# A change to a kernel

A Trainium2 kernel in raw Bass. Each change is traced through the code before it is run; then its result is given, and at the end why.

## The inputs

From the reference program:

~~~python
D_MODEL = 1024
BATCH = 1
SEQ = 256
DEPTH = 1
DEC_BATCH = 1
DEC_SEQ = 256
PAST_LEN = 128
N_MOD = 6
D_SGU = D_MODEL
CHUNK = 128
SGU_HEADS = D_SGU // 128
SGU_HEAD_DIM = D_SGU // SGU_HEADS
D_POOL = D_MODEL
POOL_WINDOWS = (2, 4, 8, 16)
POOL_GROUPS = len(POOL_WINDOWS)
POOL_GROUP_DIM = D_POOL // POOL_GROUPS
N_BRANCH = 2
D_IN = 2 * D_SGU + D_POOL + N_BRANCH * D_MODEL
N_GROUPS = 4
EXPERTS_PER_GROUP = 8
N_EXPERTS = N_GROUPS * EXPERTS_PER_GROUP
TOP_K = 2
D_EXPERT = D_MODEL // 2
EXPERT_BLOCK = 128
ALPHA = (2.0 * DEPTH) ** 0.25
BETA = (8.0 * DEPTH) ** -0.25
LN_EPS = 1e-5
kernel_name = "hybrid_sgu_pool_hmoe_encoder"
_drawn_inputs = setup_inputs
def setup_inputs(seed: int = 0) -> dict:
    key = jax.random.key(seed)
    ks = jax.random.split(key, 32)
    def nrm(k, shape, scale):
        return jax.random.normal(k, shape, jnp.float32) * scale
    L, D = DEPTH, D_MODEL
    return {
        "x_prompt": nrm(ks[0], (BATCH, SEQ, D), 1.0),
        "x_sample": nrm(ks[1], (DEC_BATCH, DEC_SEQ, D), 1.0),
        "c_prompt": nrm(ks[2], (BATCH, D), 1.0),
        "c_sample": nrm(ks[3], (DEC_BATCH, D), 1.0),
        "w_mod": nrm(ks[4], (L, D, N_MOD * D), 0.5 * D ** -0.5),
        "b_mod": nrm(ks[5], (L, N_MOD * D), 0.01),
        "w_in": nrm(ks[6], (L, D, D_IN), D ** -0.5),
        "b_in": nrm(ks[7], (L, D_IN), 0.01),
        "w_spatial": nrm(ks[8], (L, SGU_HEADS, CHUNK, CHUNK), CHUNK ** -0.5),
        "b_spatial": 1.0 + nrm(ks[9], (L, SGU_HEADS, CHUNK), 0.1),
        "sgu_g": 1.0 + nrm(ks[10], (L, D_SGU), 0.05),
        "sgu_b": nrm(ks[11], (L, D_SGU), 0.01),
        "w_pool": nrm(ks[12], (L, POOL_GROUPS, POOL_GROUP_DIM, POOL_GROUP_DIM), POOL_GROUP_DIM ** -0.5),
        "pool_scale": 1.0 + nrm(ks[13], (L, D_POOL), 0.05),
        "w_branch_a": nrm(ks[14], (L, D_SGU, D), D_SGU ** -0.5),
        "w_branch_b": nrm(ks[15], (L, D_POOL, D), D_POOL ** -0.5),
        "w_out": nrm(ks[16], (L, D, D), BETA * D ** -0.5),
        "ln1_g": 1.0 + nrm(ks[17], (L, D), 0.05),
        "ln1_b": nrm(ks[18], (L, D), 0.01),
        "w_router_group": nrm(ks[19], (L, D, N_GROUPS), D ** -0.5),
        "b_router_group": nrm(ks[20], (L, N_GROUPS), 0.01),
        "w_router_expert": nrm(ks[21], (L, D, N_EXPERTS), D ** -0.5),
        "b_router_expert": nrm(ks[22], (L, N_EXPERTS), 0.01),
        "w_exp_gate": nrm(ks[23], (L, N_EXPERTS, D, D_EXPERT), D ** -0.5),
        "w_exp_up": nrm(ks[24], (L, N_EXPERTS, D, D_EXPERT), D ** -0.5),
        "w_exp_down": nrm(ks[25], (L, N_EXPERTS, D_EXPERT, D), BETA * D_EXPERT ** -0.5),
        "ln2_g": 1.0 + nrm(ks[26], (L, D), 0.05),
        "ln2_b": nrm(ks[27], (L, D), 0.01),
    }
def setup_inputs(seed=0):
    import zlib
    import numpy as np
    out = dict(_drawn_inputs(seed))
    spreads = {}
    factors = {'b_mod': 8.0,
     'b_in': 8.0,
     'b_spatial': 8.0,
     'sgu_g': 22.994,
     'sgu_b': 64.0,
     'pool_scale': 8.0,
     'ln1_b': 5.219,
     'b_router_group': 57.491,
     'b_router_expert': 51.264,
     'ln2_b': 6.241}
    for name, (base, spread) in spreads.items():
        noise = np.random.default_rng([zlib.crc32(name.encode()), seed]).standard_normal(out[name].shape)
        drawn = base * np.exp(spread * noise) if base else spread * noise
        out[name] = __import__('jax').numpy.asarray(drawn.astype(out[name].dtype))
    for name, factor in factors.items():
        out[name] = (out[name] * factor).astype(out[name].dtype)
    return out
~~~

## The kernel

This version passes the check below. Parts that the changes do not touch are left out, as marked.

~~~python
import concourse.bass as bass
from concourse import mybir
from contextlib import ExitStack
from functools import partial
D = 1024
REQ = 2
SEQ = 256
TOK = REQ * SEQ
KC = D // 128
TILES = TOK // 128
HALF = 64
D_IN = 5 * D
NEXP = 32
NGRP = 4
EPG = NEXP // NGRP
DE = D // 2
FC = DE // 128
CAP = 64
ASSIGN = 2 * TOK
FURTHER = ASSIGN // CAP
# ... lines 21 to 26 left out
C_ID, C_LT, C_ONE, C_SEL, C_EDGE, C_IOTA, C_END = 0, 128, 256, 384, 512, 576, 608
# ... lines 28 to 32 left out
def hybrid_encoder(nc, x_prompt, x_sample, c_prompt, c_sample, w_mod, b_mod, w_in, b_in, w_spatial,
# ... lines 34 to 42 left out
    with ctx:
        base = (nc.sbuf_base + 63) // 64 * 64
        def at(name, shape, dt, off):
            return nc.alloc_sbuf_tensor_at(name, shape, dt, offset=base + off)
        def sem(name):
            return ctx.enter_context(nc.semaphore(name))
        K = 1024
        SLOT = 48 * K
        R0 = 3 * SLOT
        S0 = R0 + 16 * K
# ... lines 53 to 79 left out
        ln2_bc = at("ln2_bc", [128, 2, D], f32, 2 * SLOT)
# ... lines 81 to 85 left out
        last_t = at("last_t", [128, TILES, 128], f32, 14 * K)
        squares = at("squares", [128, D], f32, 0)
        fin = at("fin", [128, 9, TILES], f32, S0 + 3200)
        eps_col = at("eps_col", [128, 1], f32, S0 + 3392)
# ... lines 90 to 94 left out
        cst = at("cst", [128, C_END], f32, S0)
        pcol = at("pcol", [128, 64], f32, S0 + 2432)
        mod_t = at("mod_t", [128, 6, KC, REQ], f32, S0 + 2688)
        scale1p = at("scale1p", [128, KC, REQ], f32, S0 + 3072)
        st = at("st", [128, TILES, 2, 6], f32, S0 + 3200)
        mv = at("mv", [128, TILES, 2], f32, S0 + 3392)
        mv2 = at("mv2", [128, TILES, 2], f32, S0 + 3552)
        rs = at("rs", [128, 8, TILES], f32, S0 + 3424)
        modrow = at("modrow", [128, 3, 512], f32, S0 + 3584)
        prow = at("prow", [64, 128], f32, S0 + 9728 + 31232)
        route_w = at("route_w", [128, 2, TILES], f32, S0 + 2432)
        slot_p = at("slot_p", [128, 1], f32, S0 + 2464)
# ... lines 107 to 112 stand in the diff
        n0 = at("n0", [128, NEXP], f32, P0 + 128)
        side = at("side", [128, 2, 4], f32, P0 + 256)
        w_last = at("w_last", [128, TILES], f32, P0 + 288)
        assert P0 + 304 + base <= nc.sbuf_usable_end
        gate2_half = [at(f"gate2_half{r}", [128, 512], f32, o) for r, o in enumerate((T0 + 6144, S0 + 7680))]
# ... lines 118 to 132 left out
        h2_t = [at(f"h2_t{i}", [128, KC, 128], f32, T0 + 24576 + 4096 * i) for i in range(2)]
# ... lines 134 to 156 left out
        slot_of = at("slot_of", [128, NEXP, TILES], f32, S0 + 1536)
        hid_t_x = at("hid_t_x", [128, FC, CAP], f32, T0)
        sg_hid = at("sg_hid", [128, DE], f32, T0 + 36864)
        sel_x = at("sel_x", [128, TILES, 2, CAP], f32r, T0 + 4096)
# ... lines 161 to 164 left out
        B = [ctx.enter_context(nc.psum_tensor(f"bank{i}", [128, 512], f32)) for i in range(8)]
# ... lines 166 to 171 left out
        ident = cst[:, C_ID:C_ID + 128]
# ... lines 173 to 190 left out
        s_ln2 = sem("s_ln2")
# ... lines 192 to 201 left out
        pe_rt = sem("pe_rt")
        pe_lg = sem("pe_lg")
# ... lines 204 to 221 left out
        dve_h2t = sem("dve_h2t")
# ... lines 223 to 253 left out
        pe_sel = sem("pe_sel")
        act_sel = sem("act_sel")
# ... lines 256 to 259 left out
        e_half = sem("e_half")
        e_dn = [sem(f"e_dn{d}") for d in range(2)]
        y_st = [sem(f"y_st{s}") for s in range(3)]
# ... lines 263 to 268 stand in the diff
        pe_go = sem("pe_go")
        pool_go = sem("pool_go")
        dve_g = sem("dve_g")
        dve_gx = sem("dve_gx")
# ... lines 273 to 283 left out
        def parted(engine, name, more):
            parted_at[name] = nc.cur_bb
            engine.br_eq(more, 0, on_true=name + "_plain", on_false=name + "_further")
# ... lines 287 to 322 left out
        def _(sp):
# ... lines 324 to 361 left out
            sp.wait_ge(pe_rt, 2 * TILES)
            load_down(1, 1)
            def next_gate_up(e, s):
                done = sp.value_load(tab[0:1, 1, bass.ds(e - 2, 1)], min_val=0, max_val=16)
                sp.wait_ge(m_sem["gum"], e - 2)
                sp.sem_inc(sp_go, 1)
                sp.wait_ge(x_sem["gum"], done + 1)
                sp.sem_inc(sp_go, 1)
                load_gate_up(e, s)
            def next_down(e, d):
                done = sp.value_load(tab[0:1, 1, bass.ds(e - 1, 1)], min_val=0, max_val=16)
                sp.wait_ge(m_sem["ym"], e - 1)
                sp.sem_inc(sp_go, 1)
                sp.wait_ge(x_sem["ym"], done + 1)
                sp.sem_inc(sp_go, 1)
                load_down(e, d)
            sp.wait_ge(dve_rt, 2)
            for e in range(3, NEXP - 2):
                if e == 3:
                    done = sp.value_load(tab[0:1, 1, 1:2], min_val=0, max_val=16)
                    for first, freed, loaded in ((0, gum_half, e_half), (2, m_sem["gum"], e_gu[0])):
                        sp.wait_ge(freed, 1)
                        sp.sem_inc(sp_go, 1)
                        sp.wait_ge(x_sem["gum"], done + 1)
                        sp.sem_inc(sp_go, 1)
# ... lines 387 to 396 left out
            for i, written, count in ((0, pool_f, 1), (2, f_o, 2), (1, pool_f, 2)):
                sp.wait_ge(written, count)
# ... lines 399 to 401 left out
            last = TILES - 1
            sp.dma_start(y_prompt[0, HALF * last:HALF * last + HALF, :], y_second[last][0:HALF, :]).then_inc(s_out, 16)
            sp.wait_ge(s_out, 32 * TILES)
        @block.gpsimd
        def _(pool):
# ... lines 407 to 423 left out
            pool.dma_start(x_first[:, :], cst[0:1, 0:64]).then_inc(x_st, 16)
            pool.dma_start(wp_raw[:, :, :, :], w_pool[0, :, :, :].rearrange("g (k p) n -> p g k n", p=128)).then_inc(s_wp, 16)
            pool.dma_start(bs_bc[:, :, :].rearrange("p h q -> p (h q)"),
                           b_spatial[0, :, :].rearrange("h q -> (h q)").partition_broadcast(128)).then_inc(s_bs, 16)
            pool.dma_start(wr[:, :, 0:NGRP], w_router_group[0, :, :].rearrange("(p k) n -> p k n", p=128)).then_inc(s_wr, 16)
            pool.dma_start(wr[:, :, NGRP:], w_router_expert[0, :, :].rearrange("(p k) n -> p k n", p=128)).then_inc(s_wr, 16)
            pool.dma_start(br_bc[:, 0:NGRP], b_router_group[0, :].partition_broadcast(128)).then_inc(s_wr, 16)
            pool.dma_start(br_bc[:, NGRP:], b_router_expert[0, :].partition_broadcast(128)).then_inc(s_wr, 16)
            pool.wait_ge(s_param, 80)
            for n in range(8):
# ... lines 434 to 458 left out
                pool.tensor_tensor(part, part, cst[:, c:c + width], ALU.mult).then_inc(pool_win, 1)
            pool.wait_ge(dve_d, 8)
            pool.dma_start(sgu_bc[:, 0, :], sgu_g[0, :].partition_broadcast(128)).then_inc(s_sgu, 16)
            pool.dma_start(sgu_bc[:, 1, :], sgu_b[0, :].partition_broadcast(128)).then_inc(s_sgu, 16)
# ... lines 463 to 478 left out
            pool.dma_start(ln1_bc[:, 0, :], ln1_g[0, :].partition_broadcast(128)).then_inc(s_ln1, 16)
            pool.dma_start(ln1_bc[:, 1, :], ln1_b[0, :].partition_broadcast(128)).then_inc(s_ln1, 16)
            pool.wait_ge(s_rows, 64)
            for r in range(REQ):
                pool.dma_start(gate1_bc[HALF * r:HALF * r + HALF, :],
                               mod_rows_d[0, r, :, :].rearrange("c n -> (c n)").partition_broadcast(HALF)).then_inc(s_gate1, 16)
            pool.wait_ge(pe_blk, NBLK)
            for r in range(REQ):
                pool.dma_start(scale2_bc[HALF * r:HALF * r + HALF, :],
                               mod_rows_d[1, r, :, :].rearrange("c n -> (c n)").partition_broadcast(HALF)).then_inc(s_mod2, 16)
                pool.dma_start(shift2_bc[HALF * r:HALF * r + HALF, :],
                               mod_rows_d[2, r, :, :].rearrange("c n -> (c n)").partition_broadcast(HALF)).then_inc(s_mod2, 16)
            pool.wait_ge(dve_rt, 2)
            def store(y, turn, done, rows):
                row = turn * CAP
                pool.dma_start(round_y[bass.ds(row, rows), 0:512], y[0:rows, :]).then_inc(done, 16)
                pool.dma_start(round_y[bass.ds(row, rows), 512:1024], y[64:64 + rows, :]).then_inc(done, 16)
            def turns_of(e):
                more = pool.value_load(tab[0:1, 0, bass.ds(e, 1)], min_val=0, max_val=7)
                first = pool.value_load(tab[0:1, 1, bass.ds(e, 1)], min_val=0, max_val=FURTHER)
                return more, first
            def further_rounds(e, more, first):
                def store_further(r):
                    turn = pool.snap(e + 1 + first + r)
                    pool.wait_ge(x_sem["yo"], first + r + 2)
                    pool.sem_inc(pool_go, 1)
# ... lines 505 to 509 left out
            def expert(e, s):
                more, first = turns_of(e)
                pool.wait_ge(m_sem["yo"], e + 1)
                pool.indirect_dma_start(round_halves, bass.IndirectOffsetOnAxis(store_row[:, e:e + 1], 0), yout[s][:, :], None,
                                        bounds_check=2 * LAST_ROW - 1, oob_is_err=False).then_inc(y_st[s], 16)
                further_rounds(e, more, first)
# ... lines 516 to 523 left out
            pool.wait_ge(x_st, 32 * allx + 16)
            pool.sem_inc(pool_go, 1)
            for i in range(TILES):
                for j, y in enumerate((y_second, y_first)):
                    pool.indirect_dma_start(y[i][:, :], None, round_y[0:LAST_ROW, :],
                                            bass.IndirectOffsetOnAxis(pos_y[:, 1 - j, i:i + 1], 0),
                                            bounds_check=LAST_ROW - 1, oob_is_err=False).then_inc(f_g[i], 16)
            pool.wait_ge(s_ln2, 32)
            for i in range(2):
                pool.wait_ge(f_m, i + 1)
                pool.tensor_tensor(y_second[i][:, :], y_second[i][:, :], ln2_bc[:, 1, :], ALU.add).then_inc(pool_f, 1)
        @block.tensor
        def _(pe):
            def mm(out, lhsT, rhs, start=True, stop=True):
                return pe.matmul(out, lhsT, rhs, start=start, stop=stop, skip_group_check=True)
            pe.wait_ge(s_param, 80)
            pe.transpose(COL[:, 0:64], prow[0:64, :], ident[0:64, 0:64]).then_inc(pe_pro, 1)
            def mod_unit(src, kc):
# ... lines 542 to 549 stand in the diff
            mod_units0(0, 2)
            for i in range(TILES):
                pe.wait_ge(dve_n, i + 1)
                if i >= 2:
                    pe.wait_ge(act_nt, 2 * (i - 1))
                for kc in range(KC):
                    bank = B[2 * (i % 2) + kc // 4]
# ... lines 557 to 567 stand in the diff
                if freed is not None:
                    pe.wait_ge(freed, count)
                for kc in range(KC):
                    if fresh is not None and kc == KC - 1:
                        pe.wait_ge(fresh[0], KC)
                        pe.wait_ge(fresh[1], KC)
                    mm(Z[i][:, :], w_hi[i][:, kc, :], mov_lo[:, kc, :], start=(kc == 0), stop=False)
                    mm(Z[i][:, :], w_hi[i][:, kc, :], mov_hi[:, kc, :], start=False, stop=False)
                    x = mm(Z[i][:, :], w_lo[i][:, kc, :], mov_hi[:, kc, :], start=False, stop=(kc == KC - 1))
                x.then_inc(pe_blk, 1)
            def transposes(k, zs, trs):
# ... lines 579 to 581 left out
                for c in range(TILES):
                    x = pe.transpose(TR[k][:, 128 * c:128 * c + 128], g32[k][:, 128 * c:128 * c + 128], ident)
# ... lines 584 to 700 left out
            def h2_transposes(i, banks):
# ... lines 702 to 707 left out
                for hb in range(2):
                    for k in range(4):
                        x = pe.transpose(banks[hb][:, 128 * k:128 * k + 128], by_chunk[:, 4 * hb + k, :], ident)
                    x.then_inc(pe_rt, 1)
            def logits(i):
                for kc in range(KC):
                    if kc == 4 and i == TILES - 1:
                        pe.wait_ge(dve_h2t, 1)
                    elif kc % 4 == 0:
# ... lines 717 to 746 stand in the diff
            behind, ahead = request_m[:, 0, :], request_m[:, 1, :]
            def count(first, last, lhsT, src, start=False, stop=False):
                w = last - first + 1
                return mm(B[7][:, NEXP * first:NEXP * (last + 1)], lhsT,
                          both[:, src:src + w, :].rearrange("p i n -> p (i n)"), start=start, stop=stop)
            count(0, 4, nothing, 0, start=True)
            count(0, 3, before, 1)
            for back in range(1, TILES):
                count(back, 3, behind, 1)
                count(0, 3 - back, ahead, 1 + back)
            for i in range(TILES):
                x = count(4, 4, every, 1 + i, stop=(i == TILES - 1))
            x.then_inc(pe_lg, 1)
            for i in range(TILES):
                x = mm(B[6][:, 256:256 + NEXP], first_half, both[:, 1 + i, :], start=(i == 0), stop=(i == TILES - 1))
            x.then_inc(pe_lg, 1)
# ... lines 763 to 788 left out
            def h_transposes(hd, bank, sm):
                pe.sem_inc(pe_go, 1)
# ... lines 791 to 799 left out
            def select_next(e):
                if e == 0:
                    pe.wait_ge(m_sem["sl"], 2)
                    selected_alone(1, B[2], slice(0, 4)).then_inc(m_sem["xs"], 1)
                elif e == 1:
                    pe.wait_ge(dve_h2lo, TILES)
                    pe.wait_ge(m_sem["sl"], 3)
# ... lines 807 to 817 left out
            def pair_begun(n):
                pe.wait_ge(m_sem["sl"], 4 + n // 4)
# ... lines 820 to 824 left out
            def main_transposes(e):
                pe.wait_ge(m_sem["hid"], e + 1)
                h_transposes(sg_hid, B[3], m_sem)
            def main_down(e):
# ... lines 829 to 833 left out
                else:
                    pe.wait_ge(m_sem["yo"], e)
                down(hid_t, d, B[1], range(FC // 2))
                if e == 1:
# ... lines 838 to 848 stand in the diff
                    pe.wait_ge(e_half, 96)
                else:
                    pe.wait_ge(e_gu[s], loaded)
# ... lines 852 to 854 left out
                else:
                    pe.wait_ge(m_sem["xt"], 3 if e == 1 else 5 + 4 * (e // 4))
                    gate_up(partial(columns_of, e), s, B[0], m_sem, halves=(e_gu[s], loaded) if last else None)
                if last:
                    pe.wait_ge(dve_sel, 6)
# ... lines 860 to 867 stand in the diff
                    next_columns(e)
                    main_down(e)
                else:
# ... lines 871 to 885 left out
                if e < 2:
                    more, first = turns_of(e)
                    with pe.If(more > 0):
                        with pe.Fori(0, more) as r:
                            further_round(e, pe.snap(first + r))
            def residual_ahead(e):
                if e == NEXP - 2:
                    pe.wait_ge(act_res, 1)
                if e >= NEXP - 2:
                    before = pe.value_load(tab[0:1, 1, e:e + 1], min_val=0, max_val=FURTHER)
                    pe.wait_ge(x_sem["yo"], before + 1)
                    pe.sem_inc(pe_go, 1)
# ... lines 898 to 901 left out
                    residual(0, 0)
                    residual(0, 1)
            def turns_of(e):
# ... lines 905 to 914 stand in the diff
                pe.wait_ge(x_sem["xr"], turns + 1)
                x_transposes(x_rows_x, B[6]).then_inc(x_sem["xtr"], 1)
            def further_column(kc):
                return x_t_x[:, kc // 4, kc % 4, :]
            def further_gate_up(e, turns):
                pe.wait_ge(x_sem["xt"], turns + 1)
                gate_up(further_column, e % 3, B[4], x_sem)
            def further_transposes(turns):
                pe.wait_ge(x_sem["hid"], turns + 1)
                h_transposes(sg_hid, B[7], x_sem)
            def further_down(e, turns):
# ... lines 926 to 945 stand in the diff
                with pe.If(more > 1):
                    with pe.Fori(1, more) as r:
                        further_round(e, pe.snap(first + r))
                if e >= NEXP - 2:
                    done = pe.value_load(tab[0:1, 1, e + 1:e + 2], min_val=0, max_val=FURTHER)
                    pe.wait_ge(act_res, 1)
                    pe.wait_ge(x_sem["yo"], done + 1)
                    pe.sem_inc(pe_go, 1)
# ... lines 954 to 959 left out
            def residual(i, c):
                mm(sums[i][c][:, :], ident, res[:, i, 512 * c:512 * c + 512], start=True, stop=False)
            def last_rows(i):
                for c in range(2):
                    rows = slice(CAP * c, CAP * c + CAP)
                    x = mm(sums[i][c][:, :], last_t[rows, i, :], yout[1][rows, :], start=False, stop=True)
                x.then_inc(f_z, 1)
            pe.wait_ge(act_h2, TILES)
            mm(B[0][:, 0:256], ident, cst[:, 0:256])
            pe.wait_ge(m_sem["sl"], 1)
# ... lines 970 to 974 left out
            pe.sem_inc(x_sem["ym"], 1)
            pe.sem_inc(x_sem["gum"], 1)
            for e in range(NEXP - 2):
# ... lines 978 to 984 stand in the diff
            residual(1, 0)
            last_rows(1)
            pe.wait_ge(x_sem["yo"], allx + 1)
            for i in (2, 3):
# ... lines 989 to 992 left out
                for j, y in enumerate((y_first, y_second)):
                    for c in range(2):
                        mm(sums[i][c][:, :], scaling[:, j, i - 2, :], y[i][:, 512 * c:512 * c + 512], start=False, stop=False)
# ... lines 996 to 1003 left out
        def _(act):
            def copy(out, in_, scale=1.0):
                return act.activation(out, in_, ACT.Copy, scale=scale)
            def split_hi(b):
# ... lines 1008 to 1013 left out
                copy(w_hi[b % 2][:, :, :], raw[:, u % 2, :, 128 * (b % 4):128 * (b % 4) + 128]).then_inc(act_whi, 1)
# ... lines 1015 to 1018 left out
            act.dma_start(cst[:, :], consts).then_inc(s_param, 16)
# ... lines 1020 to 1057 left out
            def d_high(n):
# ... lines 1059 to 1061 left out
                copy(d_hi[:, n % 2, :], d32[n % 2][:, :]).then_inc(act_dhi, 1)
            def pool_w_high(g):
# ... lines 1064 to 1066 left out
                copy(wp_hi[:, :, :], wp_raw[:, g, :, :]).then_inc(act_wphi, 1)
            def pool_evac(g):
                for o in range(2):
# ... lines 1070 to 1075 left out
                    copy(a_hi[:, 2 * g + o, :], g32[o][:, :]).then_inc(act_phi, 1)
# ... lines 1077 to 1114 left out
            def a_high(n):
                act.wait_ge(dve_a, n + 1)
                copy(a_hi[:, n, :], d32[n % 2][:, :]).then_inc(act_ahi, 1)
# ... lines 1118 to 1130 left out
            def wo_high(c, j):
                act.wait_ge(s_w[c], 16 * 8)
                copy(wo_hi[c][j][:, :, :], raw[:, c, 2 * j:2 * j + 2, :]).then_inc(act_wohi, 1)
            for n in range(8):
# ... lines 1135 to 1143 left out
                if n == 2:
                    act.wait_ge(s_xres, 32)
                    copy(res[:, :, :], res[:, :, :], scale=ALPHA).then_inc(act_alpha, 1)
# ... lines 1147 to 1160 left out
            def h2_columns(i, hb, banks):
                act.wait_ge(pe_rt, 2 * i + hb + 1)
                if i >= 2:
                    act.wait_ge(pe_lg, i - 1)
                copy(h2_t[i % 2][:, 4 * hb:4 * hb + 4, :], banks[hb][:, :].rearrange("p (k n) -> p k n", k=4)).then_inc(act_rt, 1)
            def chunk_order(i):
                act.wait_ge(dve_h2, i + 1)
                copy(h2[i][:, :, :], z_row[i % 2][:, :].rearrange("t (p k) -> t k p", k=KC)).then_inc(act_h2, 1)
# ... lines 1169 to 1184 left out
            act.wait_ge(pe_lg, TILES + 1)
            copy(gate2_half[0][:, :], B[5][:, :])
            copy(gate2_half[1][:, :], B[1][:, :]).then_inc(act_rt, 1)
# ... lines 1188 to 1191 left out
            def rows_in(count, bank):
                act.wait_ge(m_sem["xs"], count)
                copy(x_rows[:, :], bank[:, :]).then_inc(m_sem["xr"], 1)
            for h in range(2):
                act.wait_ge(m_sem["xs"], h + 1)
                copy(x_rows[:, 256 * h:256 * h + 256], B[2 + h][:, 256 * h:256 * h + 256]).then_inc(m_sem["xr"], 1)
# ... lines 1198 to 1202 left out
            copy(res[:, :, :], res[:, :, :], scale=ALPHA).then_inc(act_res, 1)
            def gate_silu(sm, bank, sgb, n, ones):
                act.wait_ge(sm["gum"], n + ones + 1)
                act.activation(sgb[0:CAP, :], bank[0:CAP, :], ACT.Silu).then_inc(sm["silu"], 1)
            def hid_columns(sm, bank, ht, n):
                act.wait_ge(sm["htr"], n + 1)
                copy(ht[:, :, :].rearrange("p f c -> p (f c)"), bank[:, 0:FC * CAP]).then_inc(sm["ht"], 1)
            def pair_columns(n):
# ... lines 1211 to 1213 left out
                copy(out, B[2][:, :].rearrange("p (c a s) -> p a c s", c=2, a=4)).then_inc(m_sem["xt"], 1)
            act.sem_inc(x_sem["yo"], 1)
            def turns_of(e):
                more = act.value_load(tab[0:1, 0, bass.ds(e, 1)], min_val=0, max_val=7)
                first = act.value_load(tab[0:1, 1, bass.ds(e, 1)], min_val=0, max_val=FURTHER)
                return more, first
            def further_rows(turns):
                act.wait_ge(x_sem["xs"], turns + 1)
                copy(x_rows_x[0:CAP, :], B[6][0:CAP, :])
                copy(x_rows_x[CAP:128, :], B[7][CAP:128, :]).then_inc(x_sem["xr"], 1)
            def further_round(turns):
# ... lines 1225 to 1254 stand in the diff
                for n in pairs_selected(e):
                    pair_columns(n)
                if e >= 2:
                    joined_again(act, f"act_{e}")
                if e == 0:
                    for i in range(TILES):
                        copy(h2_hi[i][:, :, :], h2[i][:, :, :]).then_inc(act_h2hi, 1)
                if e == 1:
                    act.wait_ge(m_sem["xtr"], 4)
                    rows_in(5, B[4])
                if e < 2:
                    more, first = turns_of(e)
                    with act.If(more > 0):
                        with act.Fori(0, more) as r:
# ... lines 1269 to 1275 stand in the diff
                copy(y_second[i][:, :], y_second[i][:, :], scale=route_w[:, 1, i:i + 1]).then_inc(f_s, 1)
            def summed(i):
                act.wait_ge(f_z, i + 1)
# ... lines 1279 to 1303 left out
            last = TILES - 1
            act.dma_start(y_sample[0, HALF * last:HALF * last + HALF, :], y_second[last][HALF:128, :]).then_inc(s_out, 16)
# ... lines 1306 to 1312 left out
        def _(dve):
# ... lines 1314 to 1433 left out
            def v_norm(i):
                row = v_nat[:, i, :]
# ... lines 1436 to 1526 left out
            def gated_half(h):
# ... lines 1528 to 1533 left out
                row = res[:, h // 2, 512 * (h % 2):512 * (h % 2) + 512]
# ... lines 1535 to 1543 left out
            def first_norm(i):
                z, row = z_row[i % 2][:, :], res[:, i, :]
# ... lines 1546 to 1570 left out
            ch.did(dve.tensor_scalar(slots[:, 0:NEXP], cst[:, C_IOTA:C_IOTA + NEXP], 1.0, None, ALU.add))
            ch.did(dve.tensor_scalar(slots[:, NEXP:CAP], cst[:, C_IOTA:C_IOTA + NEXP], float(NEXP + 1), None, ALU.add))
            ch.did(dve.memset(both[:, 0, :], 0.0))
            ch.did(dve.tensor_copy(before_m[:, 0:2, :].rearrange("p a n -> p (a n)"), cst[:, C_LT:C_LT + 256]))
# ... lines 1575 to 1580 stand in the diff
            ch.did(dve.memset(request_m[:, 1, 0:HALF], 0.0))
            ch.did(dve.memset(request_m[0:HALF, 1, HALF:128], 1.0))
            ch.did(dve.memset(request_m[HALF:128, 1, HALF:128], 0.0))
            ch.sync()
# ... lines 1585 to 1593 stand in the diff
                                   br_bc[:, :].rearrange("p (a n) -> p a n", a=1).broadcast_to([128, TILES, NL]), ALU.add))
            def iota(w):
                return cst[:, C_IOTA:C_IOTA + w].rearrange("p (a n) -> p a n", a=1).broadcast_to([128, TILES, w])
            def col(k, w):
                return q1[:, k, :].rearrange("p (i a) -> p i a", a=1).broadcast_to([128, TILES, w])
            def first_max(src, w, kmax, kidx, tmp, out):
                link(dve.tensor_reduce(q1[:, kmax, :], src, AX.X, ALU.max))
                link(dve.tensor_tensor(tmp, src, col(kmax, w), ALU.is_equal))
                link(dve.scalar_tensor_tensor(out=tmp, in0=tmp, scalar=-64.0, in1=iota(w), op0=ALU.mult, op1=ALU.add))
                link(dve.tensor_reduce(q1[:, kidx, :], tmp, AX.X, ALU.min))
                link(dve.tensor_tensor(out, tmp, col(kidx, w), ALU.is_equal))
# ... lines 1605 to 1608 left out
            link(dve.tensor_tensor(seltmp[:, :, :, :], lg[:, :, NGRP:].rearrange("p i (g e) -> p i g e", g=NGRP),
                                   oh_g.rearrange("p i (g a) -> p i g a", a=1).broadcast_to([128, TILES, NGRP, EPG]), ALU.mult))
# ... lines 1611 to 1622 left out
            dve.wait_ge(pe_lg, TILES + 2)
# ... lines 1624 to 1636 left out
            for a in range(2):
                chosen_rows(sel[:, :, a, :], a).then_inc(m_sem["sl"], 1)
# ... lines 1639 to 1667 left out
            link(dve.tensor_reduce(half_slot, ident[:, HALF:128], AX.X, ALU.add))
            link(dve.scalar_tensor_tensor(out=half_slot, in0=slot_p[:, :], scalar=2.0, in1=half_slot, op0=ALU.mult, op1=ALU.add))
            link(dve.tensor_scalar(no_row, cnt, slot_p[:, 0:1], float(4 * LAST_ROW), ALU.is_lt, ALU.mult))
            link(dve.scalar_tensor_tensor(out=no_row, in0=earlier, scalar=2.0, in1=no_row, op0=ALU.mult, op1=ALU.add))
            link(dve.tensor_scalar(store_row[:, :], no_row, half_slot, -2.0, ALU.add, ALU.add))
            dve.wait_ge(pe_lg, TILES + 3)
# ... lines 1674 to 1677 left out
            def gate_of_slots(out, first_sem, count, of_first, of_second):
                dve.wait_ge(first_sem, count)
                dve.tensor_scalar(out[:, :], gate2_half[1][:, :], of_second, None, ALU.mult).then_inc(first_sem, 1)
                dve.wait_ge(first_sem, count + 1)
                dve.scalar_tensor_tensor(out=out[:, :], in0=gate2_half[0][:, :], scalar=of_first, in1=out[:, :],
                                         op0=ALU.mult, op1=ALU.add).then_inc(first_sem, 1)
                dve.wait_ge(first_sem, count + 2)
            def turns_of(e):
# ... lines 1686 to 1695 stand in the diff
                chosen_pair(sel_x, column.rearrange("p (a i) -> p a i", a=1).broadcast_to([128, 2, TILES])).then_inc(x_sem["sl"], 1)
            def further_columns(turns):
                dve.wait_ge(x_sem["xtr"], turns + 1)
                columns_in(x_t_x[:, :, :, :], B[6]).then_inc(x_sem["xt"], 1)
            def further_gate(e, turns):
                dve.tensor_scalar(side[:, 0, 3:4], n0[:, e:e + 1], -0.5, None, ALU.is_gt).then_inc(dve_gx, 1)
                dve.tensor_scalar(side[:, 1, 3:4], n0[:, e:e + 1], -0.5, None, ALU.is_le).then_inc(dve_gx, 1)
                dve.wait_ge(x_sem["xs"], turns + 1)
                gate_of_slots(yout_x, dve_gx, 6 * turns + 4, side[:, 0, 3:4], side[:, 1, 3:4])
            def further_hidden(turns):
                dve.wait_ge(x_sem["silu"], turns + 1)
                dve.tensor_tensor(sg_hid[CAP:128, :], B[4][CAP:128, :], sg_hid[0:CAP, :], ALU.mult).then_inc(x_sem["hid"], 1)
            def further_out(turns):
                dve.wait_ge(x_sem["ym"], turns + 2)
                dve.tensor_tensor(yout_x[:, :], B[5][:, :], yout_x[:, :], ALU.mult).then_inc(x_sem["yo"], 1)
            def further_round(e, turns):
                further_chosen(e, turns)
                further_columns(turns)
# ... lines 1714 to 1716 left out
            def chosen_group(first):
                dve.wait_ge(m_sem["xs"], 1 + first)
                dve.tensor_tensor(sel_group[:, :, :, :],
                                  slots[:, :].rearrange("p (i a s) -> p i a s", i=1, a=1).broadcast_to([128, TILES, 4, CAP]),
                                  slot_of[:, first:first + 4, :].rearrange("p a (i s) -> p i a s", s=1).broadcast_to([128, TILES, 4, CAP]),
                                  ALU.is_equal).then_inc(m_sem["sl"], 1)
# ... lines 1723 to 1726 left out
            def hidden(e):
                dve.wait_ge(m_sem["silu"], e + 1)
                dve.tensor_tensor(sg_hid[CAP:128, :], B[0][CAP:128, :], sg_hid[0:CAP, :], ALU.mult).then_inc(m_sem["hid"], 1)
# ... lines 1730 to 1737 left out
            def out_rows(e):
                s = e % 3
                dve.wait_ge(m_sem["ym"], e + 1)
                dve.tensor_tensor(yout[s][:, :], B[1][:, :], yout[s][:, :], ALU.mult).then_inc(m_sem["yo"], 1)
# ... lines 1742 to 1751 stand in the diff
                next_group(e)
                further_out(first)
                with dve.If(more > 1):
                    with dve.Fori(1, more) as r:
                        further_round(e, dve.snap(first + r))
            def expert(e):
                if e == 0:
                    hidden(e)
                    dve.wait_ge(dve_rt, 2)
                    dve.wait_ge(act_rt, 2 * TILES + 1)
                    ch.sync()
                    sides(e)
                    gate_rows(e)
                    dve.wait_ge(m_sem["xtr"], 3)
                    columns_in(x_by_expert[:, 1, :, :].rearrange("p (c k) s -> p c k s", c=2), B[2]).then_inc(m_sem["xt"], 1)
                    chosen_pair(sel, slot_of[:, 2:4, :]).then_inc(m_sem["sl"], 1)
                    for i in range(TILES):
                        dve.wait_ge(act_h2hi, i + 1)
# ... lines 1770 to 1775 stand in the diff
                    for half, bank in enumerate((B[2], B[4])):
                        dve.wait_ge(m_sem["xtr"], 4 + half)
                        columns_in(x_by_expert[:, 2:4, 4 * half:4 * half + 4, :], bank).then_inc(m_sem["xt"], 1)
                    chosen_group(4)
                    out_rows(e)
                else:
                    more = dve.value_load(tab[0:1, 0, bass.ds(e, 1)], min_val=0, max_val=7)
# ... lines 1783 to 1788 stand in the diff
                    out_rows(e)
                    next_group(e)
                    joined_again(dve, f"dve_{e}")
                if e < 2:
                    more, first = turns_of(e)
                    with dve.If(more > 0):
                        with dve.Fori(0, more) as r:
                            further_round(e, dve.snap(first + r))
            for e in range(NEXP - 1):
                expert(e)
            chosen_rows(is_last[:, :, :], NEXP - 1).then_inc(dve_sel, 1)
            dve.wait_ge(dve_sel, 1)
            dve.tensor_tensor(sel_last[:, :, :, :], is_last[:, :, :].rearrange("p i (a c) -> p i a c", a=1).broadcast_to([128, TILES, 2, CAP]),
                              w_last[:, :].rearrange("p (i a c) -> p i a c", a=1, c=1).broadcast_to([128, TILES, 2, CAP]), ALU.mult).then_inc(dve_sel, 1)
            for j in range(2):
                for i in (2, 3):
                    dve.tensor_scalar(scaling[:, j, i - 2, :], ident, route_w[:, j, i:i + 1], None, ALU.mult).then_inc(dve_sel, 1)
# ... lines 1806 to 1851 left out
            def scaled_bias(i):
                for c in range(2):
                    dve.scalar_tensor_tensor(out=y_second[i][:, 512 * c:512 * c + 512], in0=sums[i][c][:, :], scalar=fin[:, 6, i:i + 1],
                                             in1=ln2_bc[:, 1, 512 * c:512 * c + 512], op0=ALU.mult, op1=ALU.add).then_inc(f_o, 1)
# ... lines 1856 to 1861 left out
            dve.wait_ge(s_ln2, 32)
# ... lines 1863 to 1915 left out
~~~

## The check

Each version is built for the chip and then run in the instruction-level simulator with its race detector on. The run must end, and the outputs must be finite and agree with the reference within bounds. A version can fail by a data race, a semaphore race, a deadlock, NaN or inf, wrong values, a read of memory that it has not written, or a refusal by the build. The simulator fills memory that was never written with NaN and refuses most reads of bytes that still belong to an earlier tile.

## Change 1, to the kernel above

~~~diff
--- before.py
+++ after.py
@@ -107,6 +107,7 @@
         pos_y = at("pos_y", [128, 2, TILES], u32, S0 + 2496)
         tab = at("tab", [1, 2, NEXP + 1], i32, S0 + 2528)
         slots = at("slots", [128, CAP], f32, S0 + 2816)
+        next_slots = at("next_slots", [128, CAP], f32, S0 + 2048)
         T0 = S0 + 9728
         P0 = T0 + 38912
         store_row = at("store_row", [128, NEXP], u32, P0)
@@ -263,6 +264,7 @@
         x_st = sem("x_st")
         m_sem = {n: sem("e_" + n) for n in ("sl", "xs", "xr", "xtr", "xt", "gum", "silu", "hid", "htr", "ht", "ym", "yo")}
         x_sem = {n: sem("x_" + n) for n in ("sl", "xs", "xr", "xtr", "xt", "gum", "silu", "hid", "htr", "ht", "ym", "yo")}
+        dve_selx = sem("dve_selx")
         f_g = [sem(f"f_g{i}") for i in range(TILES)]
         gum_half = sem("gum_half")
         sp_go = sem("sp_go")
@@ -542,8 +544,12 @@
                 for j in range(4):
                     x = mm(MOD[32 * j:32 * j + 32, :], silu_c[:, kc, :], src[:, j, :], start=(kc == 0), stop=(kc == KC - 1))
                 x.then_inc(pe_mod, 1)
+            def keep_clock(w):
+                mm(B[4][:, 0:w], ident, cst[:, 0:w])
             def mod_units0(first, last):
                 for m in range(first, last):
+                    for _ in range({6: 2, 7: 1}.get(m, 0)):
+                        keep_clock(512)
                     pe.wait_ge(s_m0[m], 16)
                     mod_unit(modraw0[m][:, :, :], m)
             pe.wait_ge(act_pro, 1)
@@ -557,11 +563,14 @@
                     x = pe.transpose(bank[:, 128 * (kc % 4):128 * (kc % 4) + 128], xin[:, i, 128 * kc:128 * kc + 128], ident)
                 x.then_inc(pe_xt, 1)
             mod_units0(2, KC)
+            keep_clock(256)
             pe.wait_ge(act_nt, 2 * TILES)
             pe.wait_ge(dve_row0, 1)
             for k in range(4):
                 x = pe.transpose(B[3][:, 128 * k:128 * k + 128], modrow[:, 0, 128 * k:128 * k + 128], ident)
             x.then_inc(pe_modcol, 1)
+            keep_clock(512)
+            keep_clock(256)
             def block_at(b, i, mov_hi, mov_lo, freed, count, fresh=None):
                 pe.wait_ge(act_whi, b + 1)
                 pe.wait_ge(dve_wlo, b + 1)
@@ -717,30 +726,30 @@
                         pe.wait_ge(act_rt, 2 * i + kc // 4 + 1)
                     x = mm(B[6][:, 64 * i:64 * i + NGRP + NEXP], h2_t[i % 2][:, kc, :], wr[:, kc, :], start=(kc == 0), stop=(kc == KC - 1))
                 x.then_inc(pe_lg, 1)
-            def keep_clock(n):
-                for _ in range(n):
-                    mm(B[7][:, :], ident, cst[:, 0:512])
+            def clock_kept(n):
+                mm(B[7][:, 0:n], ident, cst[:, 0:n])
             h2_transposes(0, (B[4], B[5]))
             pe.wait_ge(dve_gated, 6)
             h2_transposes(1, (B[0], B[1]))
             pe.wait_ge(dve_gated, 8)
             h2_transposes(2, (B[2], B[3]))
             logits(0)
-            keep_clock(1)
+            clock_kept(512)
             logits(1)
-            keep_clock(1)
+            clock_kept(512)
             logits(2)
             pe.wait_ge(act_rt, 2)
             h2_transposes(3, (B[4], B[5]))
-            keep_clock(1)
+            clock_kept(256)
             logits(3)
-            keep_clock(2)
+            clock_kept(512)
+            clock_kept(512)
             for r, bank in enumerate((B[5], B[1])):
                 for c in range(2):
                     j = 2 + c
                     x = mm(bank[64 * c:64 * c + 64, :], cst[32 * j:32 * j + 2, C_SEL + 64 * r:C_SEL + 64 * r + 64], modrow[32 * j:32 * j + 2, 2, :])
             x.then_inc(pe_lg, 1)
-            keep_clock(1)
+            clock_kept(512)
             mm(B[7][:, 0:256], ident, cst[:, 0:256])
             pe.wait_ge(dve_rt, 1)
             before, every, nothing, first_half = (before_m[:, j, :] for j in range(4))
@@ -838,11 +847,10 @@
                     pe.wait_ge(m_sem["xr"], 5)
                     x_transposes(x_rows, B[4]).then_inc(m_sem["xtr"], 1)
                 down(hid_t, d, B[1], range(FC // 2, FC)).then_inc(m_sem["ym"], 1)
-            def expert(e, last=False):
+            def main_gate_up(e):
                 s = e % 3
                 loaded = 32 * (e // 3 + 1) + (32 if s == 0 and e >= 3 else 0)
-                if e:
-                    more = pe.value_load(tab[0:1, 0, bass.ds(e, 1)], min_val=0, max_val=7)
+                last = e == NEXP - 1
                 if e == 3:
                     pe.wait_ge(e_half, 64)
                 if last:
@@ -860,8 +868,12 @@
                     for i in range(TILES):
                         x = pe.transpose(B[2][:, 128 * i:128 * i + 128], sel_last[:, i, :, :].rearrange("p a c -> p (a c)"), ident)
                     x.then_inc(pe_sel, 1)
+            def expert(e):
+                if e:
+                    more = pe.value_load(tab[0:1, 0, bass.ds(e, 1)], min_val=0, max_val=7)
                 if e >= 2:
                     parted(pe, f"pe_{e}", more)
+                main_gate_up(e)
                 if e < 2:
                     select_next(e)
                     main_transposes(e)
@@ -905,10 +917,10 @@
                 more = pe.value_load(tab[0:1, 0, bass.ds(e, 1)], min_val=0, max_val=7)
                 first = pe.value_load(tab[0:1, 1, bass.ds(e, 1)], min_val=0, max_val=16)
                 return more, first
-            def further_selected(turns):
+            def further_selected(turns, chosen, count):
                 pe.wait_ge(dve_h2lo, TILES)
                 pe.wait_ge(x_sem["yo"], turns + 1)
-                pe.wait_ge(x_sem["sl"], turns + 1)
+                pe.wait_ge(chosen, count)
                 selected(sel_x, B[6], 0)
                 selected(sel_x, B[7], 1).then_inc(x_sem["xs"], 1)
             def further_columns(turns):
@@ -926,20 +938,21 @@
                 pe.wait_ge(x_sem["ht"], turns + 1)
                 down(hid_t_x, e % 2, B[5], range(FC)).then_inc(x_sem["ym"], 1)
             def further_round(e, turns):
-                further_selected(turns)
+                further_selected(turns, x_sem["sl"], turns + 1)
                 further_columns(turns)
                 further_gate_up(e, turns)
                 further_transposes(turns)
                 further_down(e, turns)
             def with_further(e):
                 more, first = turns_of(e)
+                further_selected(first, dve_selx, e)
+                main_gate_up(e)
+                further_columns(first)
                 for n in pairs_selected(e):
                     pair_begun(n)
                     pair_ended(n)
-                further_selected(first)
+                further_gate_up(e, first)
                 main_transposes(e)
-                further_columns(first)
-                further_gate_up(e, first)
                 main_down(e)
                 further_transposes(first)
                 further_down(e, first)
@@ -978,7 +991,7 @@
                 expert(e)
             allx = pe.value_load(tab[0:1, 1, NEXP:NEXP + 1], min_val=0, max_val=FURTHER)
             expert(30)
-            expert(31, last=True)
+            expert(31)
             pe.wait_ge(act_sel, 1)
             pe.wait_ge(m_sem["yo"], NEXP)
             last_rows(0)
@@ -1225,30 +1238,33 @@
                 further_rows(turns)
                 gate_silu(x_sem, B[4], sg_hid, turns, 1)
                 hid_columns(x_sem, B[7], hid_t_x, turns)
+            def main_silu(e):
+                gate_silu(m_sem, B[0], sg_hid, e, 0)
+                if e == NEXP - 1:
+                    for j, row in enumerate((ln2_g, ln2_b)):
+                        act.dma_start(ln2_bc[:, j, :], row[0, :].partition_broadcast(128)).then_inc(s_ln2, 16)
+                    act.wait_ge(pe_sel, 1)
+                    copy(last_t[:, :, :].rearrange("p i n -> p (i n)"), B[2][:, :]).then_inc(act_sel, 1)
             def with_further(e):
                 more, first = turns_of(e)
+                further_rows(first)
+                main_silu(e)
                 for n in pairs_selected(e):
                     pair_columns(n)
-                further_rows(first)
                 hid_columns(m_sem, B[3], hid_t, e)
                 gate_silu(x_sem, B[4], sg_hid, first, 1)
                 hid_columns(x_sem, B[7], hid_t_x, first)
                 with act.If(more > 1):
                     with act.Fori(1, more) as r:
                         further_round(act.snap(first + r))
-            def expert(e, last=False):
+            def expert(e):
                 if e == 0:
                     act.wait_ge(dve_rt, 2)
                 else:
                     more = act.value_load(tab[0:1, 0, bass.ds(e, 1)], min_val=0, max_val=7)
-                gate_silu(m_sem, B[0], sg_hid, e, 0)
-                if last:
-                    for j, row in enumerate((ln2_g, ln2_b)):
-                        act.dma_start(ln2_bc[:, j, :], row[0, :].partition_broadcast(128)).then_inc(s_ln2, 16)
-                    act.wait_ge(pe_sel, 1)
-                    copy(last_t[:, :, :].rearrange("p i n -> p (i n)"), B[2][:, :]).then_inc(act_sel, 1)
                 if e >= 2:
                     parted(act, f"act_{e}", more)
+                main_silu(e)
                 if e < 2:
                     rows_in(e + 3, B[2])
                 hid_columns(m_sem, B[3], hid_t, e)
@@ -1269,7 +1285,7 @@
                             further_round(act.snap(first + r))
             for e in range(NEXP - 1):
                 expert(e)
-            expert(31, last=True)
+            expert(31)
             act.activation(fin[:, 4, 0:1], eps_col[:, :], ACT.Sqrt).then_inc(act_sq, 1)
             def second_scaled(i):
                 act.wait_ge(f_g[i], 32)
@@ -1575,6 +1591,9 @@
             ch.did(dve.memset(before_m[:, 2, :], 0.0))
             ch.did(dve.memset(before_m[0:HALF, 3, :], 1.0))
             ch.did(dve.memset(before_m[HALF:128, 3, :], 0.0))
+            dve.wait_ge(pe_rt, 2 * TILES)
+            dve.wait_ge(pe_lg, 2)
+            dve.tensor_copy(h2_t[1][:, 4:8, :], B[5][:, :].rearrange("p (k n) -> p k n", k=4)).then_inc(dve_h2t, 1)
             ch.did(dve.memset(request_m[0:HALF, 0, :], 1.0))
             ch.did(dve.memset(request_m[HALF:128, 0, 0:HALF], 0.0))
             ch.did(dve.memset(request_m[HALF:128, 0, HALF:128], 1.0))
@@ -1585,9 +1604,6 @@
             link(dve.tensor_tensor(slot_tmp[:, :, :], ident.rearrange("p (a n) -> p a n", a=2),
                                    slots[:, :].rearrange("p (a n) -> p a n", a=1).broadcast_to([128, 2, CAP]), ALU.mult))
             ch.did(dve.tensor_reduce(slot_p[:, :], slot_tmp[:, :, :].rearrange("p a n -> p (a n)"), AX.X, ALU.add))
-            dve.wait_ge(pe_rt, 2 * TILES)
-            dve.wait_ge(pe_lg, 2)
-            dve.tensor_copy(h2_t[1][:, 4:8, :], B[5][:, :].rearrange("p (k n) -> p k n", k=4)).then_inc(dve_h2t, 1)
             dve.wait_ge(pe_lg, TILES)
             NL = NGRP + NEXP
             link(dve.tensor_tensor(lg[:, :, :], B[6][:, 0:256].rearrange("p (i n) -> p i n", i=TILES)[:, :, 0:NL],
@@ -1686,10 +1702,22 @@
                 more = dve.value_load(tab[0:1, 0, bass.ds(e, 1)], min_val=0, max_val=7)
                 first = dve.value_load(tab[0:1, 1, bass.ds(e, 1)], min_val=0, max_val=16)
                 return more, first
-            def further_chosen(e, turns):
+            def further_ahead(e):
+                first = dve.value_load(tab[0:1, 1, bass.ds(e, 1)], min_val=0, max_val=FURTHER)
+                dve.wait_ge(x_sem["yo"], first + 1)
+                dve.wait_ge(x_st, 32 * first + 16)
+                dve.wait_ge(dve_selx, 1)
+                dve.tensor_tensor(sel_x[:, :, :, :],
+                                  next_slots[:, :].rearrange("p (i a s) -> p i a s", i=1, a=1).broadcast_to([128, TILES, 2, CAP]),
+                                  slot_of[:, e, :].rearrange("p (i a s) -> p i a s", a=1, s=1).broadcast_to([128, TILES, 2, CAP]),
+                                  ALU.is_equal).then_inc(dve_selx, 1)
+            def further_counted(e):
                 column = slot_of[:, e, :]
                 dve.tensor_scalar(column, column, float(CAP), None, ALU.subtract).then_inc(dve_gx, 1)
                 dve.tensor_scalar(n0[:, e:e + 1], n0[:, e:e + 1], float(CAP), None, ALU.subtract).then_inc(dve_gx, 1)
+            def further_chosen(e, turns):
+                further_counted(e)
+                column = slot_of[:, e, :]
                 dve.wait_ge(x_sem["yo"], turns + 1)
                 dve.wait_ge(x_st, 32 * turns + 16)
                 dve.wait_ge(dve_gx, 6 * turns + 2)
@@ -1742,10 +1770,13 @@
             def with_further(e):
                 more, first = turns_of(e)
                 dve.wait_ge(dve_g, 2 * (e // 3 + 1) + 2 * e)
-                further_chosen(e, first)
+                dve.wait_ge(dve_selx, e)
+                further_counted(e)
+                dve.wait_ge(dve_gx, 6 * first + 2)
+                dve.sem_inc(x_sem["sl"], 1)
+                further_columns(first)
                 hidden(e)
                 gate_rows(e)
-                further_columns(first)
                 further_gate(e, first)
                 further_hidden(first)
                 out_rows(e)
@@ -1770,6 +1801,7 @@
                         dve.tensor_tensor(h2_lo[i][:, :, :], h2[i][:, :, :], h2_hi[i][:, :, :].bitcast(f32), ALU.subtract).then_inc(dve_h2lo, 1)
                     out_rows(e)
                 elif e == 1:
+                    dve.tensor_scalar(next_slots[:, :], slots[:, :], float(CAP), None, ALU.add).then_inc(dve_selx, 1)
                     hidden(e)
                     dve.wait_ge(m_sem["yo"], e)
                     gate_rows(e)
@@ -1783,6 +1815,7 @@
                     dve.wait_ge(m_sem["yo"], e)
                     if e % 3 == 0:
                         sides(e)
+                    further_ahead(e)
                     parted(dve, f"dve_{e}", more)
                     hidden(e)
                     gate_rows(e)
~~~

### Trace

1. Hunks in order.
 - `next_slots` at S0+2048 (256 bytes per partition); new semaphore `dve_selx`.
 - PE prologue: `keep_clock(w)` writes B[4] from `ident` and `cst`, around modulation units 6 and 7 and around the B[3] transposes.
 - PE router: `keep_clock` becomes `clock_kept` on B[7], with changed widths.
 - PE experts: the gate/up part becomes `main_gate_up(e)`, issued after `parted` in both branches.
 - PE `further_selected` takes a semaphore and a count; `with_further` is reordered.
 - ACT: `main_silu(e)` moves into both branches, and `further_rows(first)` goes before it.
 - DVE: the `h2_t[1]` copy moves up; `further_ahead(e)` and `further_counted(e)` are added; `with_further` is reordered.

2. Whose bytes does `next_slots` take? `cst` is 608 floats, S0 to S0+2432. Columns 512 to 575 are C_EDGE, bytes 2048 to 2304, which is exactly `next_slots`. `slot_of` is 32*4*4 = 512 bytes at 1536, ending at 2048. C_IOTA begins at 2304. So only C_EDGE is overwritten. The printed use of edge-like columns is GpSimd's `cst[:, c:c + width]` feeding `pool_win`, in the pooling stage. The clock matmuls read at most `cst[:, 0:512]`, ending at byte 2048. The write happens at DVE expert 1, after routing has finished, and `slots` was written many synced links earlier. Aliases in left-out lines cannot be checked.

3. Do the `dve_selx` counts match? Expert 1 adds 1. `further_ahead(2)` makes 2, `further_ahead(3)` makes 3, `further_ahead(16)` makes 16, `further_ahead(31)` makes 31. PE waits `chosen, count` with count e, and DVE waits `dve_selx, e`. The counts agree, also when the expert takes its plain branch, because `further_ahead` precedes `parted`. Every increment comes from one in-order engine.

4. Is the early selection the right one? The old first round subtracted 64 from `slot_of[:, e, :]` and compared it with 1..64. The new one compares the unsubtracted column with `next_slots`, 65..128. The matches are equal for exact integers. `further_counted` then subtracts 64, so the round at r = 1 subtracts again through `further_chosen` and sees ranks 129 to 192 as 1..64. Views are [128, 4, 2, 64] on both inputs and output, three free dimensions, like `chosen_group`; the engine is DVE on SBUF, which is legal. The read of `next_slots` follows `dve.wait_ge(dve_selx, 1)`.

5. Can `sel_x` be overwritten while PE reads it? It now changes at every e >= 2. `further_ahead(e)` waits `x_sem["yo"]` for first + 1, where `first` counts the rounds of earlier experts and the 1 is ACT's initial increment. Each yo follows the PE selection of its round through `ym`. With first = 0 the ACT increment is enough; with first = 3 three finished rounds are needed. The overwrite is ordered. Two consecutive plain experts write `sel_x` twice on DVE, with `dve.wait_ge(m_sem["yo"], e)` between, met by `out_rows(e - 1)`, a later instruction of the same FIFO engine. `sel_x` occupies T0+4096 to T0+6144; `gate2_half[0]` begins at T0+6144 and `hid_t_x` ends at T0+1024.

6. Is `slot_of` overwritten under its own reader? `dve.wait_ge(dve_selx, e)` stands before `further_counted(e)`, so the comparison has completed. The Trainium skill says the DRAIN alone does not make a same-engine read-after-write safe; this wait and `dve_gx` carry the dependencies.

7. Counts of `dve_gx` and `x_sem["sl"]`. A first round adds 2 in `further_counted`, 2 in `further_gate`, 2 in `gate_of_slots`: six. The wait for 6 * first + 2 holds, and `gate_of_slots` begins from 6 * turns + 4. `dve.sem_inc(x_sem["sl"], 1)` replaces the increment of the removed `chosen_pair`. It runs on the sequencer, behind the waits for `dve_selx` and `dve_gx`, and PE takes the first round from `dve_selx`. For the next round PE needs first + 2, supplied by a real `chosen_pair`. Earlier `sl` increments landed before the yo already waited for.

8. Does `yout_x` keep its protection? `further_gate` writes it; the wait for `x_st` at 32 * first + 16 now sits in `further_ahead`, earlier on the same engine. All stores of earlier turns are counted in full, so no partial DMA count passes it. The stores need only earlier yo values, so no cycle arises.

9. Order in a further branch. PE: selection into B[6] and B[7], main gate/up, further transposes, pairs, further gate/up, main transposes, main down, further transposes, further down. ACT: rows, main SiLU, pairs, main columns, further SiLU, further columns. DVE: columns, hidden, gate rows, further gate, further hidden, output. PE's `further_columns` waits xr, which ACT gives before waiting for gum. DVE gives xt after xtr, before waiting for silu. PE's `further_gate_up` waits only for xt. Main transposes wait for hid, which needs silu, which needs gum already issued. Further hidden needs the ACT SiLU, which needs main htr and x gum, both issued before PE waits for x hid. No cycle within the expert.

10. A cross-expert cycle? PE now waits at the head of e for DVE, which may be in `next_group(e - 1)`. `chosen_group(first)` waits `m_sem["xs"]` for 1 + first: for 8 that is 9, five early counts plus four pairs. `main_gate_up(8)` waits xt 13, so the four pairs of group 8 come from experts up to 7. A deadlock would need `next_group` to wait on pairs PE issues in the following expert. The schedule of `pairs_selected` and `next_group` is left out; nothing printed shows such a wait.

11. Shared scratch. `sg_hid` takes main SiLU, then further SiLU. ACT's `hid_columns(m_sem, ...)` waits htr between them, so PE has read the main values. B[6] and B[7] of an earlier round are drained by yo, required again in `further_selected`.

12. Last expert. `main_gate_up(31)` sets `last` itself and `main_silu(31)` issues the ln2 loads in exactly one executed branch, giving `s_ln2` 32. Slot 2 held expert 29, finished by gum of 31; `last_t` in slot 0 follows `pe_sel`, after expert 30's rounds in PE order. DVE's run of expert 31 and the addresses of `sel_last` and `is_last` are left out.

13. Moved `h2_t[1]` copy. It waits `pe_rt` 8 and `pe_lg` 2, as before, so B[5] is complete and logits(1) has released the buffer. Its producer, `h2_transposes(3)`, precedes logits(3), which waits `dve_h2t`. The memsets and slot work that now follow feed PE only after `dve_rt`. No cycle; PE's later gate matmul into B[5] comes after logits(3).

14. Clock matmuls. `s_param` 80 is waited earlier on PE, so `cst` is written. B[7] is rewritten by `count(0, 4, nothing, 0, start=True)` and 512 columns fit one bank. B[4] in the prologue: the visible transposes use B[0] to B[3]. The assignments of MOD, COL and Z are left out; a MOD on B[4] would be ruined, but nothing printed places it there. If COL is there, `act_pro` precedes the first modulation unit. The `keep_clock` name is not rebound, so `mod_units0` keeps its version.

15. Weighing: no fault follows from the printed lines. The riskiest new access is the unconditional write of `sel_x`, ordered after PE's reads by `dve.wait_ge(x_sem["yo"], first + 1)`. Remaining doubt lies in left-out aliases, the B[4] assignment and the pair schedule. The forecast is a pass.

Verdict before the run: it passes the check (chance of passing: 80 in 100).

### Result

The version passed the check. It also gave the right result on a Trainium2 chip.

## Why change 1 passed

A near version was refused by the build:

~~~text
AssertionError: scalar_tensor_tensor: in0 lowers to [[64, 128], [0, 4], [0, 2], [1, 64]], which has 3 free dimensions of more than one element; the compiler back end takes at most two besides the partition dimension (contiguous dimensions merge: slice or rearrange the operand so that they do, or issue one scalar_tensor_tensor per outer index) (the compiler back end: "ScalarTensorTensor instruction requires 2D or 3D inputs")
  line 1327, in hybrid_encoder: @block.vector
  line 1829, in _: expert(e)
  line 1816, in expert: further_ahead(e)
  line 1708, in further_ahead: dve.scalar_tensor_tensor(out=sel_x[:, :, :, :],
~~~

From that version to this one:

~~~diff
--- before.py
+++ after.py
@@ -108,4 +108,5 @@
         tab = at("tab", [1, 2, NEXP + 1], i32, S0 + 2528)
         slots = at("slots", [128, CAP], f32, S0 + 2816)
+        next_slots = at("next_slots", [128, CAP], f32, S0 + 2048)
         T0 = S0 + 9728
         P0 = T0 + 38912
@@ -945,5 +946,5 @@
             def with_further(e):
                 more, first = turns_of(e)
-                further_selected(first, dve_selx, e - 1)
+                further_selected(first, dve_selx, e)
                 main_gate_up(e)
                 further_columns(first)
@@ -1706,9 +1707,9 @@
                 dve.wait_ge(x_sem["yo"], first + 1)
                 dve.wait_ge(x_st, 32 * first + 16)
-                dve.scalar_tensor_tensor(out=sel_x[:, :, :, :],
-                                         in0=slots[:, :].rearrange("p (i a s) -> p i a s", i=1, a=1).broadcast_to([128, TILES, 2, CAP]),
-                                         scalar=float(CAP),
-                                         in1=slot_of[:, e, :].rearrange("p (i a s) -> p i a s", a=1, s=1).broadcast_to([128, TILES, 2, CAP]),
-                                         op0=ALU.add, op1=ALU.is_equal).then_inc(dve_selx, 1)
+                dve.wait_ge(dve_selx, 1)
+                dve.tensor_tensor(sel_x[:, :, :, :],
+                                  next_slots[:, :].rearrange("p (i a s) -> p i a s", i=1, a=1).broadcast_to([128, TILES, 2, CAP]),
+                                  slot_of[:, e, :].rearrange("p (i a s) -> p i a s", a=1, s=1).broadcast_to([128, TILES, 2, CAP]),
+                                  ALU.is_equal).then_inc(dve_selx, 1)
             def further_counted(e):
                 column = slot_of[:, e, :]
@@ -1770,5 +1771,5 @@
                 more, first = turns_of(e)
                 dve.wait_ge(dve_g, 2 * (e // 3 + 1) + 2 * e)
-                dve.wait_ge(dve_selx, e - 1)
+                dve.wait_ge(dve_selx, e)
                 further_counted(e)
                 dve.wait_ge(dve_gx, 6 * first + 2)
@@ -1801,4 +1802,5 @@
                     out_rows(e)
                 elif e == 1:
+                    dve.tensor_scalar(next_slots[:, :], slots[:, :], float(CAP), None, ALU.add).then_inc(dve_selx, 1)
                     hidden(e)
                     dve.wait_ge(m_sem["yo"], e)
~~~

The place that could most easily break is the selection moved ahead of the branch: `further_ahead(e)` writes `sel_x` for every e >= 2, with operands broadcast to [128, TILES, 2, CAP].

The near version formed it in one `scalar_tensor_tensor`, adding `float(CAP)` to `slots` inside the instruction. The build refused it: in0 lowers to `[[64, 128], [0, 4], [0, 2], [1, 64]]`, three free dimensions of more than one element, and the back end takes at most two besides the partition. That rule comes from the message.

The passing version computes `slots` plus CAP once, at expert 1, into `next_slots`, and compares with `dve.tensor_tensor(..., ALU.is_equal)`, the form `chosen_group` already uses with three free dimensions. The extra increment of `dve_selx` moves the counts from e - 1 to e, and `dve.wait_ge(dve_selx, 1)` orders the read after the write.

`next_slots` covers S0+2048 to S0+2304, the C_EDGE columns 512 to 575 of `cst`. Against PE's reads, the overwriting of `sel_x` is held by `dve.wait_ge(x_sem["yo"], first + 1)`: each earlier round's output follows PE's selection. What removing either wait would do is not run.

The trace in hindsight. The forecast was right. Step 4 decided legality: "three free dimensions, like `chosen_group`; the engine is DVE on SBUF, which is legal". It points to `chosen_group`, which issues the same `tensor_tensor`, though it does not say that `scalar_tensor_tensor` would be refused. Step 5 closed the `sel_x` overwrite against PE's reads and step 3 the counts: 1 + (e - 1) = e.

Step 2 is right that "only C_EDGE is overwritten" within `cst`: C_SEL is columns 384 to 512 and C_EDGE 512 to 576. It did not compare `pos_y`, `tab` and `slots`, but they start at S0+2496, S0+2528 and S0+2816, beyond S0+2304.

Steps 2, 10, 12 and 14 rested partly on left-out lines: aliases, the pair schedule, `sel_last` and `is_last`, and B[4]. The pass settles these for the simulator on the paths that this run executed, and the correct chip result agrees.

To carry over. When an operation with broadcast operands is moved or fused on the Vector engine, count the free dimensions left after contiguous ones merge against that instruction's own limit: here `scalar_tensor_tensor` took two where `tensor_tensor` took three. When a precomputed operand replaces the fusion, check its bytes and every shifted semaphore count.
